# A change to a kernel

A Trainium2 kernel in Tile. Each change is traced through the code before it is run; then its result is given, and at the end why.

## The inputs

From the reference program:

~~~python
D_MODEL = 2048
BATCH = 1
SEQ = 512
DEPTH = 1
GMLP_CHUNK = 128
GMLP_GROUPS = 4
GMLP_GROUP_DIM = 128
GMLP_WIDTH = GMLP_GROUPS * GMLP_GROUP_DIM
DN_HEADS = 8
DN_HEAD_DIM = 128
DN_WIDTH = DN_HEADS * DN_HEAD_DIM
DN_CONV = 4
DN_CHUNK = 64
XA_HEADS = 4
XA_HEAD_DIM = 128
XA_WIDTH = XA_HEADS * XA_HEAD_DIM
N_MEM = 256
MIX_WIDTH = GMLP_WIDTH + DN_WIDTH + XA_WIDTH
EPS = 1e-6
SEG_WIDTHS = (GMLP_WIDTH, GMLP_WIDTH, GMLP_WIDTH,
              DN_WIDTH, DN_WIDTH, DN_WIDTH, DN_WIDTH, DN_HEADS, DN_HEADS,
              XA_WIDTH, XA_WIDTH)
IN_WIDTH = sum(SEG_WIDTHS)
SPLIT_POINTS = tuple(sum(SEG_WIDTHS[:i + 1]) for i in range(len(SEG_WIDTHS) - 1))
CHUNK = 64
Q_BLOCK = 128
HEAD_DIM = 128
D_MIX = D_MODEL
D_SB = D_MIX // 2
D_CH = D_MIX - D_SB
N_HEADS_SB = D_SB // HEAD_DIM
N_HEADS_CH = D_CH // HEAD_DIM
LEFT_CHUNKS = 8
BAND = LEFT_CHUNKS + 1
REL_CLIP = 256
N_REL = REL_CLIP + CHUNK
D_IN = 4 * D_SB + 4 * D_CH
NORM_EPS = 1e-6
NEG_BIG = -1e30
def setup_inputs(seed=0):
    out = dict(first_inputs(seed))
    for name, value in second_inputs(seed + 1).items():
        if name != "x":
            out[name + "_2"] = value
    return out
def setup_inputs(seed=0):
    import zlib
    import numpy as np
    out = dict(_drawn_inputs(seed))
    spreads = {}
    factors = {'gmlp_ln_g': 4.169,
     'gmlp_ln_b': 3.996,
     'gmlp_bs': 3.055,
     'mem_norm_g': 8.0,
     'norm_g_2': 6.546,
     'q_norm_g_2': 8.0,
     'k_norm_g_2': 8.0,
     'rel_bias_2': 8.0}
    for name, (base, spread) in spreads.items():
        noise = np.random.default_rng([zlib.crc32(name.encode()), seed]).standard_normal(out[name].shape)
        drawn = base * np.exp(spread * noise) if base else spread * noise
        out[name] = __import__('jax').numpy.asarray(drawn.astype(out[name].dtype))
    for name, factor in factors.items():
        out[name] = (out[name] * factor).astype(out[name].dtype)
    return out
~~~

## The kernel

This version passes the check below. Parts that the changes do not touch are left out, as marked.

~~~python
import math
import numpy as np
import concourse.bass as bass
import concourse.tile as tile
from concourse import mybir
F32 = mybir.dt.float32
F32R = mybir.dt.float32r
AF = mybir.ActivationFunctionType
ALU = mybir.AluOpType
AX = mybir.AxisListType
P = 128
S = 512
D = 2048
KT = D // P
TB = S // P
M = 256
MB = M // P
EPS = 1e-6
HD = 128
SCALE = HD ** -0.5
C_GU, C_GV, C_GZ, C_DQ, C_DK, C_DV, C_DZ = 0, 512, 1024, 1536, 2560, 3584, 4608
C_AB, C_CQ, C_CZ = 5632, 5648, 6160
NB = 2
# ... lines 24 to 31 left out
B_SQ, B_SK, B_SV, B_SG, B_CQ, B_CK, B_CV, B_CG = (1024 * _i for _i in range(8))
class Ctx:
    pass
class Task:
    def __init__(self, gen, ready):
        self.gen, self.ready, self.done = gen, ready, False
class Flow:
    def __init__(self):
        self.t, self.tasks, self.at = 0.0, [], {}
    def spawn(self, gen, delay=0.0):
        t = Task(gen, self.t + delay)
        self.tasks.append(t)
        return t
    def _step(self, task):
        try:
            pe, delay = next(task.gen)
            self.t += pe
            task.ready = self.t + delay
        except StopIteration:
            task.done = True
            self.tasks.remove(task)
    def main(self, ns):
        self.t += ns
        for task in list(self.tasks):
            if task.ready <= self.t:
                self._step(task)
    def join(self, *tasks):
        while not all(t.done for t in tasks):
            ready = [t for t in self.tasks if t.ready <= self.t]
            if ready:
                for t in ready:
                    self._step(t)
            else:
                self.t = min(t.ready for t in self.tasks)
    def mark(self, key, delay):
        self.at[key] = self.t + delay
    def after(self, *keys):
        while not all(k in self.at and self.t >= self.at[k] for k in keys):
            yield 0.0, 200.0
def split(nc, hi, lo, src, scale=None, lo_engine=None):
    e = lo_engine or nc.vector
    if scale is None:
        nc.scalar.copy(hi, src)
        e.tensor_tensor(lo, src, hi.bitcast(F32), op=ALU.subtract)
    else:
        nc.scalar.activation(hi, src, AF.Copy, scale=scale)
        e.scalar_tensor_tensor(lo, src, scale, hi.bitcast(F32), op0=ALU.mult, op1=ALU.subtract)
class Weights:
    def __init__(self, nc, raw, hl, ahead):
        self.nc, self.raw, self.hl, self.ahead = nc, raw, hl, ahead
        self.src, self.done, self.made, self.count = [], {}, 0, 0
    def add(self, ap):
        self.src.append(ap)
    def prep(self, upto):
        nc = self.nc
        while self.made < min(upto, len(self.src)):
            i = self.made
            r = self.raw.tile([P, 1024], F32, name=f"wr{i}", tag="wr")
            nc.sync.dma_start(r, self.src[i])
            hi = self.hl.tile([P, 1024], F32R, name=f"wh{i}", tag="wh")
            lo = self.hl.tile([P, 1024], F32R, name=f"wl{i}", tag="wl")
            nc.scalar.copy(hi, r)
            e = nc.gpsimd if i > 16 and i % 2 else nc.vector
            e.tensor_tensor(lo, r, hi.bitcast(F32), op=ALU.subtract)
            self.done[i] = (hi, lo)
            self.made += 1
    def next(self):
        i = self.count
        self.count += 1
        self.prep(i + 1 + self.ahead)
        return self.done.pop(i)
def emit(tc, I, O, dbg=None):
    nc = tc.nc
    from contextlib import ExitStack
    with ExitStack() as st:
        c = Ctx()
        c.nc, c.tc, c.dbg, c.flow = nc, tc, dbg or {}, Flow()
        c.const = st.enter_context(tc.tile_pool(name="const", bufs=1))
        c.act = st.enter_context(tc.tile_pool(name="act", bufs=1))
        raw = st.enter_context(tc.tile_pool(name="wraw", bufs=3))
        hl = st.enter_context(tc.tile_pool(name="whl", bufs=4))
        c.ps = st.enter_context(tc.tile_pool(name="ps", bufs=2, space=bass.MemoryType.PSUM))
        c.dram = st.enter_context(tc.tile_pool(name="dram", bufs=2, space=bass.MemoryType.DRAM))
# ... lines 115 to 118 left out
        c.Ah = [c.act.tile([P, S], F32R, name=f"Ah{k}") for k in range(KT)]
        c.Al = [c.act.tile([P, S], F32R, name=f"Al{k}") for k in range(KT)]
        c.Mt = c.act.tile([P, KT, S], F32, name="Mt")
# ... lines 122 to 126 left out
def dump(c, name, ap, idx=None):
    if name in c.dbg:
        dst = c.dbg[name] if idx is None else c.dbg[name][idx]
        c.nc.scalar.dma_start(dst, ap)
def pool(c, name, bufs):
    return c.tc.tile_pool(name=name, bufs=bufs, reuse_waits="tile")
def ptile(c, tag, name):
    return c.ps.tile([P, 512], F32, name=name, tag=tag)
def constants(c, I):
    nc, p = c.nc, c.const
    c.cols = p.tile([P, 4, KT], F32, name="cols")
    nc.scalar.dma_start(c.cols, I["gcols"])
    c.ident = p.tile([P, P], F32, name="ident")
    nc.gpsimd.dma_start(c.ident, I["consts"][:, 0])
    c.ones = p.tile([P, 1], F32, name="ones")
    nc.gpsimd.memset(c.ones, 1.0)
    c.neg_half = p.tile([P, 16], F32, name="neg_half")
    nc.gpsimd.memset(c.neg_half, -0.5)
    c.row = p.tile([P, S], F32, name="row")
    c.rx = p.tile([P, TB], F32, name="rx")
    c.rI = p.tile([P, P], F32R, name="rI")
    nc.gpsimd.tensor_copy(c.rI, c.ident)
def chunk_constants(c, I, p):
    nc = c.nc
    c.c1 = p
    c.mi = p.tile([P, 64], F32, name="mi")
    nc.scalar.dma_start(c.mi, I["consts"][:, 5, 0:64])
    c.rM1 = p.tile([P, P], F32R, name="rM1")
    c.fold = p.tile([P, 16], F32, name="fold")
    nc.scalar.dma_start(c.fold, I["consts"][:, 9, 0:16])
def rsqrt_small(c, out, in_, eps):
    nc = c.nc
    n = 1
    for d in in_.shape[1:]:
        n *= d
    nc.vector.tensor_scalar(out, in_, eps, None, op0=ALU.add)
    h = c.neg_half[:, :n]
    if len(out.shape) == 3:
        h = h.rearrange("p (a b) -> p a b", a=out.shape[1])
    nc.gpsimd.tensor_tensor(out, out, h, op=ALU.pow)
def split_col(c, p, name, col, n):
    nc = c.nc
    t = p.tile([P, 2, n], F32R, name=name, tag="colsplit", bufs=2)
    nc.vector.tensor_copy(t[:, 0], col)
    nc.vector.tensor_tensor(t[:, 1], col, t[:, 0].bitcast(F32), op=ALU.subtract)
    return t
def row_of(c, out, t, n):
    nc = c.nc
    for b in range(n):
        for i in range(2):
            nc.tensor.matmul(out[:, b * P:(b + 1) * P], lhsT=t[:, i, b:b + 1].to_broadcast([P, P]), rhs=c.rI,
                             start=(i == 0), stop=(i == 1))
def mm3(nc, out, lhs, rhs, start, stop, **kw):
    nc.tensor.matmul(out, lhsT=lhs[0], rhs=rhs[0], start=start, stop=False, **kw)
    nc.tensor.matmul(out, lhsT=lhs[0], rhs=rhs[1], start=False, stop=False, **kw)
    nc.tensor.matmul(out, lhsT=lhs[1], rhs=rhs[0], start=False, stop=stop, **kw)
def cut(pair, sl):
    return pair[0][:, sl], pair[1][:, sl]
def split_tiles(c, p, tag, name, src, n=S, scale=None, bufs=None):
    hi = p.tile([P, n], F32R, name=name + "h", tag=tag + "h", bufs=bufs)
    lo = p.tile([P, n], F32R, name=name + "l", tag=tag + "l", bufs=bufs)
    if len(src.shape) == 3:
        split(c.nc, *(t.rearrange("p (b t) -> p b t", b=src.shape[1]) for t in (hi, lo)), src, scale=scale)
    else:
        split(c.nc, hi, lo, src, scale=scale)
    return hi, lo
def feature(c, rhs_h=None, rhs_l=None, n=S, q=None, after=None):
    rhs_h, rhs_l = rhs_h or c.Ah, rhs_l or c.Al
    q = ptile(c, "m", f"f{c.w.count}") if q is None else q
    for half in range(2):
        wh, wl = c.w.next()
        for kk in range(8):
            k = half * 8 + kk
            mm3(c.nc, q, cut((wh, wl), slice(kk * 128, kk * 128 + 128)), (rhs_h[k], rhs_l[k]), k == 0, k == KT - 1)
            if after:
                after(k)
            c.flow.main(3 * n / 2.4 + 10)
    return q
TAGS = [["x", "x", "m", "m"], ["sc", "sc", "o", "o"]]
# ... lines 206 to 208 left out
    def run(ws, j0):
        for b in range(blocks):
            for n, w in enumerate(ws):
                for kk in range(2):
                    k = 2 * (j0 + n) + kk
                    mm3(c.nc, q[b], cut((lhs_h[k], lhs_l[k]), slice(b * P, b * P + P)),
                        cut(w, slice(kk * 512, kk * 512 + 512)), k == 0, k == KT - 1)
                    c.flow.main(650)
            if each and j0 + len(ws) == 8:
                each(b, q[b])
# ... lines 219 to 227 left out
def first_block(c, I):
    nc, tc, flow = c.nc, c.tc, c.flow
    c.kd = c.dram.tile([P, 4, M], F32, name="kmem", tag="kmem", bufs=1)
    c.vd = c.dram.tile([P, MB, 512], F32, name="vmem", tag="vmem", bufs=1)
    with pool(c, "c1", 1) as c1:
        chunk_constants(c, I, c1)
        with pool(c, "mem", 1) as p:
            memory(c, I, p)
        delta(c, I)
    c.nga = 2
    with pool(c, "gm", 2) as p:
        gates(c, I, p)
# ... lines 240 to 262 left out
def memory(c, I, p):
    nc, flow = c.nc, c.flow
    mh = [p.tile([P, M], F32R, name=f"mh{k}") for k in range(KT)]
    ml = [p.tile([P, M], F32R, name=f"ml{k}") for k in range(KT)]
# ... lines 267 to 275 left out
    acc = p.tile([P, S], F32, name="macc")
    rs = p.tile([P, MB], F32, name="mrs")
    row = p.tile([P, M], F32, name="mrow_s")
    def stats():
        for g in range(8):
            t = p.tile([P, S], F32, name=f"msq{g}", tag="sq", bufs=4)
            nc.scalar.activation(t, c.M[8 + g], AF.Square, scale=D ** -0.5)
            nc.gpsimd.tensor_copy(acc, t) if g == 0 else nc.gpsimd.tensor_tensor(acc, acc, t, op=ALU.add)
            yield 0, 800
        nc.gpsimd.tensor_tensor(acc[:, 0:M], acc[:, 0:M], acc[:, M:], op=ALU.add)
        yield 0, 10000
        q = ptile(c, "x", "mss")
        for b in range(MB):
            nc.tensor.matmul(q[:, b:b + 1], lhsT=acc[:, b * P:(b + 1) * P], rhs=c.ones, start=True, stop=True)
        rsqrt_small(c, rs, q[:, 0:MB], EPS)
        t = split_col(c, p, "mcs", rs, MB)
# ... lines 292 to 306 left out
    def each(b, q):
        if b == 0:
            flow.join(st)
            for i in range(4):
                t = p.tile([P, M], F32, name=f"mk{i}", tag="mk", bufs=2)
                nc.vector.tensor_tensor(t, qs[i], row, op=ALU.mult)
                nc.sync.dma_start(c.kd[:, i], t)
                dump(c, "mk", t, i)
        t = p.tile([P, 512], F32, name=f"mv{b}", tag="mv", bufs=2)
        nc.vector.tensor_scalar(t, q, rs[:, b:b + 1], None, op0=ALU.mult)
        nc.sync.dma_start(c.vd[:, b], t)
# ... lines 318 to 320 left out
def token_norm(c, I, p):
    nc, flow = c.nc, c.flow
    acc = p.tile([P, S], F32, name="xacc")
    for k in range(KT):
# ... lines 325 to 328 left out
        t = p.tile([P, S], F32, name=f"xsq{k}", tag="sq", bufs=4)
        nc.scalar.activation(t, c.M[k], AF.Square, scale=D ** -0.5)
        nc.gpsimd.tensor_copy(acc, t) if k == 0 else nc.gpsimd.tensor_tensor(acc, acc, t, op=ALU.add)
    flow.mark("x", 0)
    yield 0, 5000
    q = ptile(c, "x", "xss")
    for b in range(TB):
        nc.tensor.matmul(q[:, b:b + 1], lhsT=acc[:, b * P:(b + 1) * P], rhs=c.ones, start=True, stop=True)
    rsqrt_small(c, c.rx, q[:, 0:TB], EPS)
    t = split_col(c, p, "xcs", c.rx, TB)
# ... lines 339 to 343 left out
def decay_weights(c, I, p):
    nc = c.nc
    w = p.tile([P, KT, 32], F32, name="abw")
    nc.gpsimd.memset(w, 0.0)
    nc.scalar.dma_start(w[:, :, 0:16], I["w_ab"])
    nc.gpsimd.tensor_tensor(w[:, :, 0:16], w[:, :, 0:16], c.cols[:, 1].unsqueeze(2).to_broadcast([P, KT, 16]), op=ALU.mult)
    return w
def decay_projection(c, w, norm):
    nc = c.nc
    q = ptile(c, "m", "ab")
    for i in range(4):
        for g in range(4):
            k = 4 * i + g
            nc.tensor.matmul(q[g * 32:g * 32 + 32], lhsT=w[:, k], rhs=c.M[k], start=(i == 0), stop=(i == 3), tile_position=(0, g * 32))
        c.flow.main(900)
    c.flow.join(norm)
    c.ab = c.M[0]
    nc.vector.tensor_tensor(c.ab, q, c.row, op=ALU.mult)
NT = 3
def decay(c, I):
    nc = c.nc
    q = ptile(c, "x", "abT")
    for b in range(TB):
        nc.tensor.matmul(q[:, b * 16:(b + 1) * 16], lhsT=c.ab[:, b * P:(b + 1) * P], rhs=c.fold, start=True, stop=True)
    q3 = q[:, 0:TB * 16].rearrange("p (b f) -> p b f", b=TB)
    n = [P, TB, 8]
    small = c.M[1][:, 0:8 * TB * 8].rearrange("p (a b f) -> p a b f", a=8, b=TB)
    cc = c.Mt[:, 2:4].rearrange("p a (b i) -> p (a b) i", b=4)[:, 0:5]
    nc.sync.dma_start(cc[:, 0:4], I["consts"][:, 1:5])
    nc.sync.dma_start(cc[:, 4], I["consts"][:, 8])
    nc.gpsimd.tensor_copy(c.rM1, cc[:, 1])
    a, e, u, d, ru, l, g = (small[:, i] for i in range(7))
    rows = small[:, 7, 0:2]
    nc.sync.dma_start(rows, I["ab_rows"].partition_broadcast(P))
    nc.vector.tensor_tensor(a, q3[:, :, 0:8], rows[:, 0:1].to_broadcast(n), op=ALU.add)
    c.beta = c.c1.tile(n, F32, name="beta")
    nc.scalar.activation(c.beta, q3[:, :, 8:16], AF.Sigmoid)
    nc.scalar.activation(e, a, AF.Abs)
    nc.scalar.activation(e, e, AF.Exp, scale=-1.0)
    nc.vector.tensor_scalar(u, e, 1.0, None, op0=ALU.add)
    nc.vector.tensor_scalar(d, u, -1.0, None, op0=ALU.add)
# ... lines 385 to 390 left out
    al = small[:, 7, 2:3]
    nc.scalar.activation(al, rows[:, 1:2], AF.Exp)
    nc.vector.scalar_tensor_tensor(g, l, -1.0, al.to_broadcast(n), op0=ALU.mult, op1=ALU.mult)
    dump(c, "g", g)
    dump(c, "beta", c.beta)
    c.gh = c.c1.tile(n, F32R, name="gh")
    c.gl = c.c1.tile(n, F32R, name="gl")
    nc.vector.tensor_copy(c.gh, g)
    nc.vector.tensor_tensor(c.gl, g, c.gh.bitcast(F32), op=ALU.subtract)
    c.convw = c.c1.tile([P, 24, 4], F32, name="convw")
    nc.sync.dma_start(c.convw, I["convw"])
    c.dng = c.c1.tile([P, 1], F32, name="dng")
# ... lines 403 to 406 left out
    for i in range(5):
        nc.tensor.matmul(q4[:, i], lhsT=cc[:, i], rhs=g, start=True, stop=True)
    c.eg = c.c1.tile([P, 5, TB, 8], F32, name="eg")
    nc.scalar.activation(c.eg, q4, AF.Exp)
    c.flow.mark("decay", 0)
    yield 450, 0
def delta_decays(c, s):
# ... lines 414 to 418 left out
    for j in range(NB):
        h = s.hb + j
        Gh = p.tile(n4, F32R, name=f"Gh{h}", tag="Gh", bufs=1)
        Gl = p.tile(n4, F32R, name=f"Gl{h}", tag="Gl", bufs=1)
        nc.gpsimd.tensor_tensor(Gh, mi, c.gh.bitcast(F32)[:, :, h:h + 1].to_broadcast(n4), op=ALU.mult)
        nc.gpsimd.tensor_tensor(Gl, mi, c.gl.bitcast(F32)[:, :, h:h + 1].to_broadcast(n4), op=ALU.mult)
        yield 0, 5000
        q = ptile(c, "x", f"df{h}")
        q4 = q[:, 0:256].rearrange("p (b i) -> p b i", b=TB)
        nc.tensor.matmul(q4, lhsT=c.rM1, rhs=Gh, start=True, stop=False)
        nc.tensor.matmul(q4, lhsT=c.rM1, rhs=Gl, start=False, stop=True)
        e = p.tile(n4, F32, name=f"E{h}", tag="E", bufs=3)
        nc.scalar.activation(e, q4, AF.Exp)
        nc.gpsimd.tensor_tensor(e, e, mi, op=ALU.mult)
        s.E.append(e)
        yield 250, 1500
    c.flow.mark(("E", s.hb), 1000)
def chunks(t):
    return t.rearrange("p (b a i) -> p b a i", b=TB, a=2)
def conv(c, p, t, y, out):
    nc = c.nc
    q = scaled_feature(c, p)
    nc.scalar.activation(y, q, AF.Copy, scale=c.convw[:, t, 3:4])
    for s in (1, 2, 3):
        nc.vector.scalar_tensor_tensor(y[:, s:], q[:, :S - s], c.convw[:, t, 3 - s:4 - s], y[:, s:],
                                       op0=ALU.mult, op1=ALU.add)
    nc.scalar.activation(out, chunks(y) if len(out.shape) == 4 else y, AF.Silu)
def delta_features(c, s, tasks):
    nc, p, flow, hb = c.nc, s.p, c.flow, s.hb
    s.KQ = []
    s.AI = p.tile([P, 2, NB, TB, 64], F32, name=f"AI{hb}", tag="AI")
    s.sc = p.tile([P, 7, NB, TB], F32, name=f"sc{hb}", tag="scal")
    for j in range(NB):
        kq = p.tile([P, TB, 4, 64], F32, name=f"kq{hb + j}", tag="kq", bufs=2 * NB)
# ... lines 453 to 464 left out
    for j in range(NB):
        h = hb + j
        v = p.tile([P, S], F32, name=f"v{h}", tag="t", bufs=NT)
# ... lines 468 to 473 left out
def delta_keys(c, s):
# ... lines 475 to 478 left out
    for j in range(NB):
# ... lines 480 to 485 left out
        junk = p.tile([P, P], F32, name=f"jk{h}", tag="r")
        for b in range(TB):
            nc.scalar.activation(junk, q[:, b * P:(b + 1) * P], AF.Square, accum_out=ss[:, b:b + 1])
        nc.vector.tensor_scalar(ss, ss, EPS, None, op0=ALU.add)
        nc.gpsimd.tensor_tensor(rk, ss, c.neg_half[:, 0:TB], op=ALU.pow)
        bt = c.beta[:, :, h]
        nc.vector.tensor_tensor(kds, rk, c.eg[:, 1, :, h], op=ALU.mult)
# ... lines 493 to 495 left out
        kd = p.tile([P, TB, P], F32, name=f"kd{h}", tag="kd", bufs=2 * NB)
# ... lines 497 to 500 left out
        for m, f in enumerate((sA, rk)):
            nc.gpsimd.tensor_tensor(AI[:, m, j], s.E[j], f.unsqueeze(2).to_broadcast(n4), op=ALU.mult)
        yield 900, 0
        pair_products(c, s, j, 0, "kk")
        yield 500, 0
    NU = NB * TB
    AI3 = AI[:, 0].rearrange("p h t i -> p (h t) i")
    d1 = c.dram.tile([4, NU, 32, 32], F32, name=f"d1_{hb}", tag="d1")
    d2 = c.dram.tile([4, NU, 32, 32], F32, name=f"d2_{hb}", tag="d2")
# ... lines 510 to 512 left out
    A = c.Mt[0:4 * NU, 0:2].rearrange("p a (j i) -> p (a j) i", i=32)
    X = c.Mt[0:4 * NU, 2:4].rearrange("p a (j i) -> p (a j) i", i=32)
    tmp = p.tile([4 * NU, 512], F32, name=f"it{hb}", tag="it", bufs=1)
    nc.sync.dma_start(A, d1.rearrange("a u j i -> (a u) j i"))
    nc.gpsimd.memset(X, 0.0)
    nc.gpsimd.memset(X.rearrange("p a b -> p (a b)")[:, ::33], 1.0)
    DA, DX = (bass.AP(t.tensor, t.offset, [t.ap[0], [16 * 33, 2], [32, 16], [1, 16]]) for t in (A, X))
    for j in range(15):
# ... lines 521 to 524 left out
    U, V = X[:, 0:16, 16:], A[:, 16:, 0:16]
    for m in range(0, 16, 2):
        n = [4 * NU, 2, 16, 16 - m]
        t = tmp[:, 0:32 * (16 - m)].rearrange("p (m i j) -> p m i j", m=2, i=16)
        nc.vector.tensor_tensor(t, X[:, m:m + 2, m:16].unsqueeze(2).to_broadcast(n),
                                A[:, m:16, 16:].rearrange("p j i -> p i j").unsqueeze(1).to_broadcast(n), op=ALU.mult)
        nc.vector.tensor_reduce(V[:, m:m + 2], t, axis=AX.X, op=ALU.add, negate=True)
    for i in range(0, 16, 2):
        n = [4 * NU, 16, 2, i + 2]
# ... lines 534 to 538 left out
    s.TT = p.tile([P, NB, TB, 64], F32, name=f"TT{hb}", tag="TT")
    T3 = s.TT.rearrange("p h t i -> p (h t) i")
    nc.gpsimd.memset(s.TT, 0.0)
    for u, pr, co in quarters:
        nc.sync.dma_start(T3[pr, :, co], d2[u].rearrange("u j i -> j u i"))
    TU = p.tile([P, NU, 32], F32, name=f"TU{hb}", tag="TU", bufs=1)
    nc.vector.transpose(TU, T3[:, :, 0:32])
    yield 0, INV
    W = p.tile([P, NU, 32], F32, name=f"iw{hb}", tag="iw", bufs=1)
    q = ptile(c, "x", f"i1_{hb}")[:, 0:NU * 32].rearrange("p (u i) -> p u i", u=NU)
    halves = [(slice(a * 64, a * 64 + 32), slice(a * 64 + 32, a * 64 + 64)) for a in range(2)]
    for a, (lo, hi) in enumerate(halves):
        for u in range(NU):
            nc.tensor.matmul(q[hi, u], lhsT=AI3[lo, u, 32:64], rhs=TU[lo, u], start=True, stop=True,
                             tile_position=(a * 64, a * 64 + 32))
    for lo, hi in halves:
# ... lines 555 to 557 left out
    for a, (lo, hi) in enumerate(halves):
        for u in range(NU):
            nc.tensor.matmul(q[lo, u], lhsT=W[hi, u], rhs=T3[hi, u, 32:64], start=True, stop=True,
                             tile_position=(a * 64 + 32, a * 64))
    for lo, hi in halves:
# ... lines 563 to 566 left out
def pair_products(c, s, j, m, name):
    nc, kq = c.nc, s.KQ[j]
    q = ptile(c, "x", f"{name}{s.hb + j}")[:, 0:256].rearrange("p (b i) -> p b i", b=TB)
    for b in range(TB):
        for a in range(2):
            nc.tensor.matmul(q[a * 64:a * 64 + 64, b], lhsT=kq[:, b, 3 * a], rhs=kq[:, b, (3 * a, 1 + a)[m]], start=True, stop=True)
    nc.vector.tensor_tensor(s.AI[:, m, j], s.AI[:, m, j], q, op=ALU.mult)
def delta_queries(c, s):
# ... lines 575 to 597 left out
def delta_scan(c, s, before):
# ... lines 599 to 602 left out
    KQ, NV, TT, AI, KD = s.KQ, s.NV, s.TT, s.AI, s.KD
    PO = [ptile(c, "o", f"po{hb + j}") for j in range(NB)]
    ot = [p.tile([P, TB, P], F32, name=f"ot{hb + j}", tag="ot", bufs=NB) for j in range(NB)]
    state = [None] * NB
    for n in range(8):
# ... lines 608 to 610 left out
        for j in range(NB):
# ... lines 612 to 614 left out
            if n:
                nc.tensor.matmul(q[j][:, 0:128], lhsT=KQ[j][:, b, 2 * a:2 * a + 2], rhs=state[j], start=True, stop=True)
                rt = p.tile([P, P], F32, name=f"r{h}_{n}", tag="r")
                nc.vector.scalar_tensor_tensor(rt[pa], q[j][pa, 0:128], c.eg[pa, 0, b, h:h + 1], r[j], op0=ALU.mult, op1=ALU.add)
# ... lines 619 to 621 left out
        for j in range(NB):
            h = hb + j
            nc.tensor.matmul(q[j][pa, 128:256], lhsT=TT[pa, j, b], rhs=r[j], start=True, stop=True)
            t = p.tile([P, P], F32, name=f"vn{h}_{n}", tag="vn")
            nc.vector.tensor_scalar(t[pa], q[j][pa, 128:256], s.sc[pa, 4, j, b:b + 1], None, op0=ALU.mult)
            vn.append(t[pa])
        yield 110 * NB, LAT
        for j in range(NB):
            h = hb + j
            if n < 7:
                nc.tensor.matmul(q[j][:, 256:384], lhsT=KD[j][pa, b], rhs=vn[j], start=True, stop=True)
                t = p.tile([P, P], F32, name=f"s{h}_{n}", tag="s", bufs=2 * NB)
                if n:
# ... lines 635 to 638 left out
        for j in range(NB):
            h = hb + j
            w = PO[j][po, b * P:(b + 1) * P]
            nc.tensor.matmul(w, lhsT=AI[pa, 1, j, b], rhs=vn[j], start=True, stop=True)
            if n:
                nc.scalar.copy(ot[j][po, b], q[j][po, 0:128])
# ... lines 645 to 648 left out
    f = p.tile([P, 2, NB, TB], F32, name=f"of{hb}", tag="of")
    for j in range(NB):
        junk = p.tile([P, P], F32, name=f"oj{hb + j}", tag="r")
# ... lines 652 to 663 left out
        nc.scalar.activation(chunks(c.M[4 + h]), chunks(q)[:, :, ::-1], AF.Copy, scale=c.dng)
        dump(c, "ob", c.M[4 + h], h)
        yield 430, 0
LAT = 2200
INV = 52000
CONV = 11000
CONVQ = 11000
OT = 7000
def gates(c, I, p):
    nc, flow = c.nc, c.flow
    xk = c.Mt[:, 12:14].rearrange("p a (h m) -> p (a h) m", m=M)
    xv = c.Mt[:, 14:16]
    nc.sync.dma_start(xk, c.kd)
    nc.sync.dma_start(xv, c.vd)
    c.km = [p.tile([P, 4, M], F32R, name=f"km{i}", bufs=1) for i in "hl"]
    c.vm = [p.tile([P, MB, 512], F32R, name=f"vm{i}", bufs=1) for i in "hl"]
    split(nc, *c.km, xk)
    split(nc, *c.vm, xv)
    tasks = []
    for h in range(4):
        q = split_tiles(c, p, "xq", f"xq{h}", scaled_feature(c, p, SCALE))
        tasks.append(flow.spawn(cross_attention(c, h, p, q, tasks[-1] if tasks else None), 2500))
    s = gmlp(c, I, p)
    for h in range(4):
        flow.join(tasks[h])
        gate(c, p, 12 + h)
    gate(c, p, 10)
    flow.join(s)
    gate(c, p, 11)
    for k in range(KT):
        split(nc, c.Ah[k], c.Al[k], c.M[k])
        dump(c, "mix", c.M[k], k)
def gate(c, p, k):
    nc = c.nc
    t = scaled_feature(c, p)
    nc.scalar.activation(t, t, AF.Silu)
    nc.vector.tensor_tensor(c.M[k], c.M[k], t, op=ALU.mult)
def cross_attention(c, h, p, qhl, before):
    nc = c.nc
    while before and not before.done:
        yield 0, 300
    pr = p.tile([P, TB, M], F32, name=f"xp{h}", tag="xp", bufs=1)
    st = p.tile([P, 3, TB], F32, name=f"xs{h}", tag="xs")
    km = (c.km[0][:, h], c.km[1][:, h])
    for u in range(2):
        q = ptile(c, "x", f"xs{h}_{u}")
        q3 = q.rearrange("p (b m) -> p b m", b=2)
        for v in range(2):
            mm3(nc, q3[:, v], cut(qhl, slice((2 * u + v) * P, (2 * u + v + 1) * P)), km, True, True)
        nc.vector.tensor_reduce(st[:, 0, 2 * u:2 * u + 2], q3, axis=AX.X, op=ALU.max, negate=True)
        for v in range(2):
            b = 2 * u + v
            nc.scalar.activation(pr[:, b], q3[:, v], AF.Exp, bias=st[:, 0, b:b + 1], accum_out=st[:, 1, b:b + 1])
        yield 650, 0
    nc.vector.reciprocal(st[:, 2], st[:, 1])
    nc.vector.tensor_tensor(pr, pr, st[:, 2].unsqueeze(2).to_broadcast([P, TB, M]), op=ALU.mult)
    yield 0, 6000
    th = []
    for m in range(MB):
        q = ptile(c, "x", f"xt{h}_{m}")
        for b in range(TB):
            nc.tensor.transpose(q[:, b * P:(b + 1) * P], pr[:, b, m * P:(m + 1) * P], c.ident)
        th.append(split_tiles(c, p, "xt", f"xt{h}_{m}", q))
        yield 430, 0
    yield 0, 2000
    y = ptile(c, "x", f"xy{h}")
    for m in range(MB):
        mm3(nc, y, tuple(v[:, m, h * P:(h + 1) * P] for v in c.vm), th[m], m == 0, m == MB - 1)
    nc.vector.tensor_copy(c.M[12 + h], y)
    dump(c, "oc", c.M[12 + h], h)
    yield 1300, 0
def gmlp(c, I, p):
    nc, flow = c.nc, c.flow
    ws = p.tile([P, 4, P], F32, name="gws", bufs=1)
    nc.sync.dma_start(ws, I["gws"])
    for g in range(4):
        nc.gpsimd.affine_select(ws[:, g], ws[:, g], pattern=[[1, P]], compare_op=ALU.is_ge, fill=0.0, base=0, channel_multiplier=-1)
    bs = p.tile([P, 4, P], F32, name="gbs", bufs=1)
    nc.sync.dma_start(bs, I["gbs"].partition_broadcast(P))
    ln = p.tile([P, 2, 512], F32, name="gln", bufs=1)
    nc.sync.dma_start(ln, I["gln"].partition_broadcast(P))
    for g in range(4):
        gate(c, p, g)
    v = p.tile([P, TB, 512], F32, name="gv", bufs=1)
    st = p.tile([P, TB, 6], F32, name="gst", bufs=1)
    mv = p.tile([P, TB, 2], F32, name="gmv", bufs=1)
    rs = p.tile([P, TB], F32, name="grs", bufs=1)
    def each(b, q):
        nc.scalar.activation(v[:, b], q, AF.Gelu_apprx_tanh, scale=c.rx[:, b:b + 1])
        nc.vector.bn_stats(st[:, b], v[:, b])
        nc.vector.bn_aggr(mv[:, b], st[:, b])
        rsqrt_small(c, rs[:, b:b + 1], mv[:, b, 1:2], EPS)
        nc.vector.tensor_scalar(v[:, b], v[:, b], mv[:, b, 0:1], rs[:, b:b + 1], op0=ALU.subtract, op1=ALU.mult)
        nc.gpsimd.tensor_tensor(v[:, b], v[:, b], ln[:, 0], op=ALU.mult)
        nc.gpsimd.tensor_tensor(v[:, b], v[:, b], ln[:, 1], op=ALU.add)
    def mix():
        for g in range(4):
            q = ptile(c, "x", f"gs{g}")
            for b in range(TB):
                nc.tensor.matmul(q[:, b * P:(b + 1) * P], lhsT=v[:, b, g * P:(g + 1) * P], rhs=ws[:, g], start=True, stop=True)
            n = [P, TB, P]
            t = p.tile(n, F32, name=f"gs{g}", tag="gt")
            nc.vector.tensor_tensor(t, q.rearrange("p (b t) -> p b t", b=TB), bs[:, g:g + 1].to_broadcast(n), op=ALU.add)
            nc.gpsimd.tensor_tensor(c.M[g], c.M[g], t.rearrange("p b t -> p (b t)"), op=ALU.mult)
            yield 950, 500
    token_group(c, c.Ah, c.Al, TB, 1, each=each)
    return flow.spawn(mix(), 11000)
def boundary(c, I, p):
    nc, flow = c.nc, c.flow
    g1, g1sq = c.cols[:, 3], p.tile([P, KT], F32, name="g1sq", bufs=1)
    nc.vector.tensor_tensor(g1sq, g1, g1, op=ALU.mult)
    acc = c.acc
    xs = []
    def load():
        if len(xs) < KT:
            xs.append(p.tile([P, S], F32, name=f"bx{len(xs)}", tag="bx"))
            nc.sync.dma_start(xs[-1], I["xT"][:, len(xs) - 1])
    def operand(k):
        if k < KT - 1:
            split(nc, c.Ah[k], c.Al[k], c.M[k], scale=c.cols[:, 2, k:k + 1])
    for k in range(3):
        load()
    for k in range(KT):
        load()
        q = feature(c, after=operand if k == KT - 1 else None)
        x = xs[k]
        nc.vector.tensor_tensor(x, x, q, op=ALU.add)
        nc.vector.tensor_scalar(c.M[k], x, g1[:, k:k + 1], None, op0=ALU.mult)
        if k == KT - 1:
            split(nc, c.Ah[k], c.Al[k], c.M[k], scale=c.cols[:, 2, k:k + 1])
        nc.scalar.activation(x, x, AF.Square, scale=D ** -0.5)
        if k:
            nc.gpsimd.tensor_tensor(acc[:, 0], acc[:, 0], x, op=ALU.add)
            nc.vector.scalar_tensor_tensor(acc[:, 1], x, g1sq[:, k:k + 1], acc[:, 1], op0=ALU.mult, op1=ALU.add)
        else:
            nc.gpsimd.tensor_copy(acc[:, 0], x)
            nc.vector.tensor_scalar(acc[:, 1], x, g1sq[:, k:k + 1], None, op0=ALU.mult)
        nc.sync.dma_start(c.y[k], c.M[k])
    m1, m2, r1, r12 = (c.r[:, i] for i in range(4))
    def rest():
        q = ptile(c, "o", "bss")
        for i in range(2):
            for b in range(TB):
                nc.tensor.matmul(q[:, i * TB + b:i * TB + b + 1], lhsT=acc[:, i, b * P:(b + 1) * P], rhs=c.ones, start=True, stop=True)
        rsqrt_small(c, r1, q[:, 0:TB], EPS)
        nc.vector.tensor_tensor(m2, q[:, TB:2 * TB], r1, op=ALU.mult)
        nc.vector.tensor_tensor(m2, m2, r1, op=ALU.mult)
        rsqrt_small(c, r12, m2, EPS)
        nc.vector.tensor_tensor(r12, r12, r1, op=ALU.mult)
        cols = [split_col(c, c.c2, f"bcs{i}", r, TB) for i, r in enumerate((r1, r12))]
        yield 1700, 7000
        for tag, row, t in zip(("o", "sc"), (c.row1, c.row), cols):
            q = ptile(c, tag, f"brow{tag}")
            row_of(c, q, t, TB)
            nc.vector.tensor_copy(row, q)
        yield 860, 0
    return flow.spawn(rest(), 9000)
def second_block(c, I, O):
    nc, tc, flow = c.nc, c.tc, c.flow
    c.y = c.dram.tile([KT, P, S], F32, name="y", tag="y", bufs=1)
    with pool(c, "c2", 1) as c2:
        c.c2 = c2
        c.r = c2.tile([P, 4, TB], F32, name="br")
        c.acc = c2.tile([P, 2, S], F32, name="bacc")
        c.row1 = c.acc[:, 0]
        with pool(c, "bd", 4) as p:
            rest = boundary(c, I, p)
        c.rest = [rest]
        attention(c, I, rest)
        output(c, O)
def attention(c, I, rest):
    nc, tc, flow = c.nc, c.tc, c.flow
    with pool(c, "b2", 2) as p:
        cc = p.tile([P, 4, P], F32, name="cc2", tag="gt")[:, 0:2]
        nc.sync.dma_start(cc, I["consts"][:, 6:8])
        c.rneg = p.tile([P, 3, P], F32R, name="rneg", bufs=1)
        nc.vector.tensor_copy(c.rneg[:, 0:2], cc[:, 0:2])
        nc.vector.tensor_scalar(c.rneg[:, 2], cc[:, 0], 1e30, None, op0=ALU.mult)
        gqk = p.tile([P, 3], F32, name="gqk", bufs=1)
        nc.sync.dma_start(gqk[:, 0:2], I["gqk"])
        nc.vector.scalar_tensor_tensor(gqk[:, 2:3], gqk[:, 0:1], SCALE, gqk[:, 1:2], op0=ALU.mult, op1=ALU.mult)
        c.gqk = gqk[:, 2:3]
        c.qkv = [c.dram.tile([4, P, TB, 512], F32, name=f"qkv{i}", tag=f"qkv{i}", bufs=1) for i in range(3)]
        tasks = []
        for h in range(8):
            if h % 4 == 0:
                token_columns(c, p, 2, h // 4)
            if h >= 2:
                flow.join(tasks[h - 2])
            v = load_columns(c, p, 2, h)
            q = split_tiles(c, p, "q", f"sq{h}", scaled_feature(c, p, SCALE))
            k = split_tiles(c, p, "k", f"sk{h}", scaled_feature(c, p))
            tasks.append(flow.spawn(stick_breaking(c, p, h, q, k, split_values(c, p, h, v), tasks[-1] if tasks else rest), 3500))
        for g in (2, 3):
            for i in (1, 0, 2):
                token_columns(c, p, i, g, i < 2)
            for h in range(4 * g, 4 * g + 4):
                tasks.append(flow.spawn(band_attention(c, I, p, h - 8, tasks[-1])))
        for k in range(KT):
            flow.join(tasks[k])
            gate(c, p, k)
        for k in range(KT):
            split(nc, c.Ah[k], c.Al[k], c.M[k])
def output(c, O):
    nc = c.nc
    with pool(c, "fin", 4) as p:
        ys = []
        def load():
            k = len(ys)
            if k < KT:
                ys.append(p.tile([P, S], F32, name=f"fy{k}", tag="fy"))
                nc.sync.dma_start(ys[k], c.y[k])
                nc.gpsimd.tensor_tensor(ys[k], ys[k], c.row1, op=ALU.mult)
        for k in range(3):
            load()
        for k in range(KT):
            load()
            q = feature(c)
            nc.vector.tensor_tensor(ys[k], ys[k], q, op=ALU.add)
            nc.sync.dma_start(O["out"][k * P:(k + 1) * P], ys[k])
def scaled_feature(c, p, scale=None):
    nc = c.nc
    q = feature(c)
    t = p.tile([P, S], F32, name=f"sf{c.w.count}", tag="ga", bufs=c.nga)
    if scale is None:
        nc.vector.tensor_tensor(t, q, c.row, op=ALU.mult)
    else:
        nc.vector.scalar_tensor_tensor(t, q, scale, c.row, op0=ALU.mult, op1=ALU.mult)
    return t
def token_columns(c, p, i, g, norm=False):
    nc = c.nc
    def each(b, q):
        c.flow.join(*c.rest)
        t = p.tile([P, 512], F32, name=f"tc{i}{g}_{b}", tag="ga", bufs=c.nga)
        nc.vector.tensor_scalar(t, q, c.r[:, 3, b:b + 1], None, op0=ALU.mult)
        if norm:
            t3 = t.rearrange("p (h d) -> p h d", h=4)
            sq = p.tile([P, 512], F32, name=f"tq{i}{g}_{b}", tag="gt")
            m = p.tile([P, 2, 4], F32, name=f"tm{i}{g}_{b}", tag="tm")
            nc.scalar.activation(sq, t, AF.Square, scale=HD ** -0.5)
            nc.vector.tensor_reduce(m[:, 0], sq.rearrange("p (h d) -> p h d", h=4), axis=AX.X, op=ALU.add)
            rsqrt_small(c, m[:, 1], m[:, 0], EPS)
            nc.vector.tensor_tensor(t3, t3, m[:, 1].unsqueeze(2).to_broadcast([P, 4, HD]), op=ALU.mult)
        nc.sync.dma_start(c.qkv[i][g, :, b], t)
    token_group(c, c.Ah, c.Al, TB, 0, each=each)
def load_columns(c, p, i, h):
    r = p.tile([P, TB, P], F32, name=f"lc{i}_{h}", tag=f"lc{i}", bufs=1)
    c.nc.sync.dma_start(r, c.qkv[i][h // 4, :, :, h % 4 * P:(h % 4 + 1) * P])
    return r
def split_values(c, p, h, r):
    vh = p.tile([P, TB, P], F32R, name=f"vh{h}", tag="vh")
    vl = p.tile([P, TB, P], F32R, name=f"vl{h}", tag="vl")
    split(c.nc, vh, vl, r)
    return vh, vl
def stick_breaking(c, p, h, q, k, v, before):
    nc = c.nc
    while before and not before.done:
        yield 0, 300
    groups = ((2, 3), (1,), (0,))
    Z, ZG, T, sps, W = {}, {}, {}, {}, {}
    for g, tag, spare in zip(groups, ("sc", "sc", "o"), ("gt", "gt", "wl")):
        n = sum(S - b * P for b in g)
        zg = ZG[g[0]] = ptile(c, tag, f"sz{h}_{g[0]}")[:, :n]
        t = T[g[0]] = p.tile([P, S], F32, name=f"st{h}_{g[0]}", tag=spare)[:, :n]
        o = 0
        for b in g:
            Z[b] = zg[:, o:o + S - b * P]
            mm3(nc, Z[b], cut(k, slice(b * P, b * P + P)), cut(q, slice(b * P, S)), o == 0, False, skip_group_check=True)
            o += S - b * P
        nc.scalar.activation(t, zg, AF.Abs)
        nc.scalar.activation(t, t, AF.Exp, scale=-1.0)
    for g in groups:
        n = sum(S - b * P for b in g)
        t, zg = T[g[0]], ZG[g[0]]
        nc.scalar.activation(t, t, AF.Ln, bias=1.0)
        nc.vector.scalar_tensor_tensor(t, zg, 0.0, t, op0=ALU.max, op1=ALU.add)
        o = 0
        for b in g:
            nc.gpsimd.affine_select(t[:, o:o + P], t[:, o:o + P], pattern=[[1, P]], compare_op=ALU.is_gt, fill=0.0, base=0, channel_multiplier=-1)
            o += S - b * P
        sp = split_tiles(c, p, f"sp{g[0]}", f"sp{h}_{g[0]}", t, n, bufs=1)
        o = 0
        for b in g:
            sps[b] = cut(sp, slice(o, o + S - b * P))
            o += S - b * P
    def weights(g):
        n = sum(S - b * P for b in g)
        for b in g:
            z = Z[b]
            nc.tensor.matmul(z[:, 0:P], lhsT=c.rI, rhs=c.rneg[:, 2], start=False, stop=False, skip_group_check=True)
            for i in range(2):
                nc.tensor.matmul(z, lhsT=c.rneg[:, 0], rhs=sps[b][i], start=False, stop=(b == TB - 1 and i == 1), skip_group_check=True)
            for b2 in range(b + 1, TB):
                o = (b2 - b) * P
                for i in range(2):
                    nc.tensor.matmul(z[:, o:], lhsT=c.rneg[:, 1], rhs=sps[b2][i], start=False, stop=(b2 == TB - 1 and i == 1),
                                     skip_group_check=True)
        w = p.tile([P, S], F32, name=f"sw{h}_{g[0]}", tag="gt")[:, :n]
        nc.scalar.activation(w, ZG[g[0]], AF.Exp)
        w = split_tiles(c, p, "w", f"sw{h}_{g[0]}", w, n)
        o = 0
        for b in g:
            W[b] = cut(w, slice(o, o + S - b * P))
            o += S - b * P
    def product(b):
        mm3(nc, y[:, b * P:], (v[0][:, b], v[1][:, b]), W[b], b == TB - 1, b == 0, skip_group_check=True)
    y = ptile(c, "o", f"sy{h}")
    yield 4900, SB[0]
    weights(groups[0])
    yield 800, SB[1]
    weights(groups[1])
    yield 1500, SB[2]
    product(3)
    product(2)
    weights(groups[2])
    yield 2800, SB[3]
    product(1)
    yield 500, 0
    product(0)
    nc.vector.tensor_copy(c.M[h], y)
    yield 650, 0
BD = (1500, 4000, 2500, 4500)
SB = (8500, 2000, 2000, 4000)
def blocks(t):
    return t.rearrange("p (b t) -> p b t", b=TB)
def band_attention(c, I, p, h, before):
    nc = c.nc
    while not before.done:
        yield 0, 300
    if h % 4 == 0:
        c.band = [load_columns(c, p, i, 8 + h) for i in range(2)]
        yield 0, 4000
    qk = c.band
    bias = p.tile([P, 512], F32, name=f"cb{h}", tag="cb", bufs=1)
    src = I["rel"]
    nc.sync.dma_start(bias, bass.AP(src.tensor, src.offset + h * 640, [[1, P], [1, 512]]))
    nc.vector.memset(bias[64:128, 448:512], -1e30)
    pair = []
    for i, tag in ((1, "k"), (0, "q")):
        z = ptile(c, "sc", f"c{tag}T{h}")
        for b in range(TB):
            nc.tensor.transpose(z[:, b * P:(b + 1) * P], qk[i][:, b], c.ident)
        pair.append(split_tiles(c, p, tag, f"c{tag}{h}", z if i else blocks(z)[:, :, ::-1], scale=None if i else c.gqk))
    k, q = pair
    if h % 4 < 3:
        c.band = [load_columns(c, p, i, 9 + h) for i in range(2)]
    yield 900, 4000
    v = load_columns(c, p, 2, 8 + h)
    st = p.tile([P, 3, TB], F32, name=f"cs{h}", tag="cs")
    pr = []
    for b in range(TB):
        n = (b + 1) * P
        z = ptile(c, "sc", f"csc{h}_{b}")[:, :n]
        mm3(nc, z, cut(q, slice(b * P, b * P + P)), cut(k, slice(0, n)), True, True)
        tag, m = (("sp2l", 384), ("sp2h", 384), ("sp1h", 384), ("sp0h", 512))[b]
        t = p.tile([P, m], F32, name=f"cp{h}_{b}", tag=tag, bufs=1)[:, :n]
        nc.vector.tensor_tensor(t, z, bias[:, 384 - b * P:], op=ALU.add)
        nc.vector.tensor_reduce(st[:, 0, b:b + 1], t, axis=AX.X, op=ALU.max, negate=True)
        nc.scalar.activation(t, t, AF.Exp, bias=st[:, 0, b:b + 1], accum_out=st[:, 1, b:b + 1])
        nc.vector.reciprocal(st[:, 2, b:b + 1], st[:, 1, b:b + 1])
        nc.vector.tensor_scalar(t, t, st[:, 2, b:b + 1], None, op0=ALU.mult)
        pr.append(t)
        yield 3 * n / 2.4, BD[0]
    v = split_values(c, p, 8 + h, v)
    yield 0, BD[3]
    y = ptile(c, "o", f"cy{h}")
    w = [None] * TB
    def transposed(b):
        n = S - b * P
        t = ptile(c, "sc", f"ct{h}_{b}")[:, :n]
        for u in range(b, TB):
            nc.tensor.transpose(t[:, (u - b) * P:(u - b + 1) * P], pr[u][:, b * P:(b + 1) * P], c.ident)
        w[b] = split_tiles(c, p, "w", f"cw{h}_{b}", t, n)
    def product(b):
        mm3(nc, y[:, b * P:], (v[0][:, b], v[1][:, b]), w[b], b == 0, b == TB - 1, skip_group_check=True)
    transposed(0)
    transposed(1)
    yield 800, BD[1]
    for b in range(TB):
        product(b)
        if b + 2 < TB:
            transposed(b + 2)
        yield (TB - b) * 160 + 200, BD[2] if b + 1 < TB else 0
    nc.vector.tensor_copy(blocks(c.M[8 + h]), blocks(y)[:, :, ::-1])
    yield 160, 0
def feature_tiles(w, starts):
    t = np.stack([w[:, s:s + 128] for s in starts])
    t = t.reshape(len(starts), 2, 8, P, 128).transpose(0, 1, 3, 2, 4)
    return np.ascontiguousarray(t).reshape(len(starts) * 2, P, 1024)
def token_tiles(w, starts):
    t = np.stack([w[:, s:s + 512] for s in starts])
    t = t.reshape(len(starts), 8, 2, P, 512).transpose(0, 1, 3, 2, 4)
    return np.ascontiguousarray(t).reshape(len(starts) * 8, P, 1024)
def by_partition(v):
    return np.ascontiguousarray(v.reshape(KT, P).T)
def constant_arrays():
    i = np.arange(P)
    same = (i[:, None] // 64) == (i[None] // 64)
    out = np.zeros((P, 10, P), np.float32)
    out[:, 0] = np.eye(P)
    out[:, 1] = same & (i[:, None] <= i[None])
    out[:, 2] = same & (i[:, None] > i[None])
    out[:, 3] = i[:, None] < 64
    out[:, 4] = i[:, None] >= 64
    out[:, 5, :64] = (i[:, None] % 64) <= np.arange(64)[None]
    out[:, 6] = -1.0 * (i[:, None] >= i[None])
    out[:, 7] = -1.0
    out[:, 9, :16] = (i[:, None] % 32) == np.arange(16)[None]
    out[:, 8] = np.roll(out[:, 1], 64, axis=1)
    return out
def layout(x, mem, ln_g, w_in, gmlp_ln_g, gmlp_ln_b, gmlp_ws, gmlp_bs, conv_w, dn_a_log, dn_dt_bias, dn_norm_g,
           mem_norm_g, w_mem_kv, w_out, final_g, norm_g_2, w_in_2, q_norm_g_2, k_norm_g_2, rel_bias_2, w_out_2):
    a = {}
    x, mem, w1, wm = x[0], mem[0], w_in[0], w_mem_kv[0]
    a["xT"] = x.T.reshape(KT, P, S).transpose(1, 0, 2)
    a["memT"] = mem.T.reshape(KT, P, M).transpose(1, 0, 2)
    a["gcols"] = np.stack([by_partition(v) for v in (mem_norm_g[0], ln_g[0], norm_g_2[0], final_g)], axis=1)
    a["w_mem"] = np.concatenate([feature_tiles(wm, [128 * h for h in range(4)]), token_tiles(wm, [512])])
    a["w_1f"] = feature_tiles(w1, FEAT1)
    a["w_1v"] = token_tiles(w1, [C_GV])
    a["w_1g"] = feature_tiles(w1, FEAT1B)
    a["w_1o"] = feature_tiles(w_out[0], range(0, D, 128))
    w2 = w_in_2[0]
    parts = []
    for g in range(2):
        parts.append(token_tiles(w2, [B_SV + 512 * g]))
        parts.append(feature_tiles(w2, [s + 128 * h for h in range(4 * g, 4 * g + 4) for s in (B_SQ, B_SK)]))
    for g in range(2):
        parts += [token_tiles(w2, [s + 512 * g]) for s in (B_CK, B_CQ, B_CV)]
    parts.append(feature_tiles(w2, [s + 128 * h for s in (B_SG, B_CG) for h in range(8)]))
    a["w_2"] = np.concatenate(parts)
    a["w_2o"] = feature_tiles(w_out_2[0], range(0, D, 128))
    a["gws"] = gmlp_ws[0].transpose(2, 0, 1)
    a["gbs"] = gmlp_bs[0]
    a["gln"] = np.stack([gmlp_ln_g[0], gmlp_ln_b[0]])
    a["gqk"] = np.stack([q_norm_g_2[0], k_norm_g_2[0]], axis=1)
    a["rel"] = rel_bias_2[0][:, np.clip(511 - np.arange(640), -63, 256) + 63]
    a["w_ab"] = w1[:, C_AB:C_AB + 16].reshape(KT, P, 16).transpose(1, 0, 2)
    a["ab_rows"] = np.stack([dn_dt_bias[0], dn_a_log[0]])
    a["convw"] = conv_w[0].T.reshape(24, P, 4).transpose(1, 0, 2)
    a["dng"] = dn_norm_g[0][:, None]
    a["consts"] = constant_arrays()
    return {k: np.ascontiguousarray(v) for k, v in a.items()}
def kernel(**inputs):
    import concourse.bacc as bacc
    from concourse.bass_utils import run_bass_kernel_spmd
    nc = bacc.Bacc("TRN2", target_bir_lowering=False, num_devices=1)
    arrays = layout(**{k: np.asarray(v) for k, v in inputs.items()})
    ins = {k: nc.dram_tensor("in_" + k, v.shape, mybir.dt.from_np(v.dtype), kind="ExternalInput").ap() for k, v in arrays.items()}
    out = nc.dram_tensor("out_0_dram", (D, S), F32, kind="ExternalOutput").ap()
    with tile.TileContext(nc) as tc:
        emit(tc, ins, {"out": out})
    r = run_bass_kernel_spmd(nc, [{"in_" + k: v for k, v in arrays.items()}], core_ids=[0])
    return np.ascontiguousarray(r.results[0]["out_0_dram"].T).reshape(1, S, D)
~~~

## The check

Each version is built for the chip and then run in the instruction-level simulator with its race detector on. The run must end, and the outputs must be finite and agree with the reference within bounds. A version can fail by a data race, a semaphore race, a deadlock, NaN or inf, wrong values, a read of memory that it has not written, or a refusal by the build. The simulator fills memory that was never written with NaN and refuses most reads of bytes that still belong to an earlier tile. Tile gives a tile its slot at its first write; tiles of one tag take their slots in the order in which the code first writes them, while other ready work may be reordered; a deadlock over slots is found when the kernel is built. The race detector takes semaphore waits and drains, with what follows from them, as order. Queue order serves between TensorE's matmuls and transposes, except in the row-tile case below; on another engine it does not order a compute instruction's write after an earlier compute instruction's read, whatever the distance. It also counts as data races, when nothing orders them, two engines on one PSUM bank and 32-partition quadrant, reads included; two matmuls from different row tiles of one tiling mode into one bank and quadrant; and two Pool instructions in which different Q7 cores both read or both write the same 16 partitions, the cores being counted from each operand's start partition. A wait on an engine's compute instruction covers its earlier compute instructions. Most reads of SBUF or PSUM bytes last written under another tensor's name are refused, padding included.

## Change 1, to the kernel above

~~~diff
--- before.py
+++ after.py
@@ -836,9 +836,8 @@
     with pool(c, "b2", 2) as p:
         cc = p.tile([P, 4, P], F32, name="cc2", tag="gt")[:, 0:2]
         nc.sync.dma_start(cc, I["consts"][:, 6:8])
-        c.rneg = p.tile([P, 3, P], F32R, name="rneg", bufs=1)
-        nc.vector.tensor_copy(c.rneg[:, 0:2], cc[:, 0:2])
-        nc.vector.tensor_scalar(c.rneg[:, 2], cc[:, 0], 1e30, None, op0=ALU.mult)
+        c.rneg = p.tile([P, 2, P], F32R, name="rneg", bufs=1)
+        nc.vector.tensor_copy(c.rneg, cc)
         gqk = p.tile([P, 3], F32, name="gqk", bufs=1)
         nc.sync.dma_start(gqk[:, 0:2], I["gqk"])
         nc.vector.scalar_tensor_tensor(gqk[:, 2:3], gqk[:, 0:1], SCALE, gqk[:, 1:2], op0=ALU.mult, op1=ALU.mult)
@@ -950,7 +949,6 @@
         n = sum(S - b * P for b in g)
         for b in g:
             z = Z[b]
-            nc.tensor.matmul(z[:, 0:P], lhsT=c.rI, rhs=c.rneg[:, 2], start=False, stop=False, skip_group_check=True)
             for i in range(2):
                 nc.tensor.matmul(z, lhsT=c.rneg[:, 0], rhs=sps[b][i], start=False, stop=(b == TB - 1 and i == 1), skip_group_check=True)
             for b2 in range(b + 1, TB):
@@ -959,7 +957,12 @@
                     nc.tensor.matmul(z[:, o:], lhsT=c.rneg[:, 1], rhs=sps[b2][i], start=False, stop=(b2 == TB - 1 and i == 1),
                                      skip_group_check=True)
         w = p.tile([P, S], F32, name=f"sw{h}_{g[0]}", tag="gt")[:, :n]
-        nc.scalar.activation(w, ZG[g[0]], AF.Exp)
+        nc.vector.tensor_scalar(w, ZG[g[0]], 0.0, None, op0=ALU.min)
+        nc.scalar.activation(w, w, AF.Exp)
+        o = 0
+        for b in g:
+            nc.gpsimd.affine_select(w[:, o:o + P], w[:, o:o + P], pattern=[[1, P]], compare_op=ALU.is_gt, fill=0.0, base=0, channel_multiplier=-1)
+            o += S - b * P
         w = split_tiles(c, p, "w", f"sw{h}_{g[0]}", w, n)
         o = 0
         for b in g:
~~~

### Trace

1. The diff, hunk by hunk.
- Hunk 1, `attention`: `c.rneg` (pool b2, `bufs=1`, F32R) shrinks from `[P, 3, P]` to `[P, 2, P]`; the copy becomes `tensor_copy(c.rneg, cc)`; the 1e30 plane is dropped.
- Hunk 2, `weights`: the matmul `z[:, 0:P]` with `c.rI` and `c.rneg[:, 2]` is removed. PSUM tags "sc" and "o".
- Hunk 3, `weights`: the ScalarE Exp from PSUM becomes a VectorE `min` from `ZG[g[0]]` into `w` (tag "gt", F32), an in-place Exp, and one GpSimd `affine_select` per block.

2. `c.rneg` shape and writers. `cc` is `[:, 0:2]` of a `[P, 4, P]` tile, so `[128, 2, 128]`, the shape of the new `c.rneg`. The DMA of `consts[:, 6:8]` fills both planes of `cc`, and the copy fills all of `c.rneg`. The remaining readers are `c.rneg[:, 0]` and `c.rneg[:, 1]`; no printed line reads plane 2. The tile is 512 bytes a partition smaller. `cc` loses one reader, so its "gt" slot frees no later than before.

3. What PSUM holds. `mm3(nc, Z[b], cut(k, ...), cut(q, slice(b * P, S)), ...)` puts key s = bP + p on partition p and query t = bP + j on column j. `t` becomes softplus(z), and the first `affine_select` keeps j − p > 0 in the diagonal block. With `rneg[:, 0][i, m] = -(i >= m)`, output partition m receives −Σ over i ≥ m of sp[i, j], and `rneg[:, 1] = -1` subtracts all keys of later blocks. For s < t the exponent is z − softplus(z) − Σ of later softplus terms, which is log sigmoid(z) minus non-negative terms, hence at most 0.

4. Does the new mask equal the old one? The old term was `rI`ᵀ · `rneg[:, 2]` = −1e30 where p ≥ j, giving Exp = 0 there. The new select has `pattern=[[1, P]]`, `channel_multiplier=-1`, `base=0`, `is_gt`: it keeps j − p > 0 and fills 0.0 where p ≥ j. The set is the same, diagonal included. At kept positions the old term added sums of zeros, so its removal changes no value.

5. Offsets by hand. Group (2, 3): n = 256 + 128 = 384; b = 2 selects `w[:, 0:128]`, o becomes 256; b = 3 selects `w[:, 256:384]`. `Z[2]` is `zg[:, 0:256]` and `Z[3]` is `zg[:, 256:384]`, so both diagonal blocks are hit. Group (1,): n = 384, select on 0:128. Group (0,): n = 512, select on 0:128. The later loop that cuts `W[b]` resets `o = 0` itself. All slices lie within n.

6. Can Exp overflow at masked positions? Where p ≥ j, every sp[i, j] with i ≥ p was zeroed by the earlier select, and later blocks cover only `z[:, o:]` with o ≥ 128, so PSUM holds the raw score z, which can be large since `norm_g_2` is scaled by 6.546. `tensor_scalar(w, ZG[g[0]], 0.0, None, op0=ALU.min)` caps it at 0 before Exp, so Exp lies in [0, 1] and the select then overwrites it. No inf is formed even on the way. At kept positions the cap only trims a rounding excess above 0, which moves the weight toward its true bound of 1.

7. Accumulation bits after the removal. The Trainium skill page "PSUM — Partial Sum Buffer" states that a first matmul clears the written bits over the whole bank on the quadrants it writes, that later ones overwrite where the bit is clear and add where it is set, and warns that a second first matmul in the same bank and quadrant breaks an open group. In group (2, 3) only `o == 0` starts; b = 3 overwrites columns 256:384 with its first matmul and sets their bits. The removed matmul had `start=False, stop=False`, so it neither opened nor closed anything, and all columns of `z` were already set by `mm3`. The `rneg[:, 0]` matmuls still add, and the stop flags are unchanged. The banks are separate live tiles.

8. Waits that leave with the removed matmul. It was the first TensorE write to `z` after the ScalarE `Abs` read and the VectorE `max` read of `zg`. The next write is now `matmul(z, lhsT=c.rneg[:, 0], rhs=sps[b][i])`. Its `rhs` comes from `split_tiles(..., t, n)`, which reads `t` after the `scalar_tensor_tensor` that read `zg`, which follows Ln, Exp and Abs on `t`. The data chain alone places that write after both PSUM reads, besides the write-after-read edge on the tile.

9. The new VectorE read of PSUM. It has one tensor input in PSUM, fp32, an immediate scalar and an SBUF output: legal. It reads after the group's last matmul through the tile dependency. No other engine then touches that bank: ScalarE now reads SBUF only, and `y` is another tile under "o". The tile's last accessor is now VectorE, and the next owner of the slot waits for that release.

10. The chain on `w`. VectorE writes `[:, :n]`, ScalarE reads and writes it in place, GpSimd reads and writes the diagonal slices, then `split` reads it on ScalarE and VectorE. Every byte read lies inside `[:, :n]`, written under the name `sw{h}_{g[0]}`. Each hop crosses engines on one tile, which Tile orders by semaphores. The GpSimd operands are in SBUF.

11. Pool neighbours. The two selects of group (2, 3) touch disjoint columns. Input and output start at partition 0 over 128 partitions, so core k serves partitions 16k to 16k+15 on both sides, as the Trainium skill page "GPSIMD Engine Reference" describes. The other printed Pool work in this block, the selects on `t` and the `pow` in `rsqrt_small`, also starts at partition 0. No two cores share 16 partitions.

12. Slots of "gt", two buffers. Order per head: `st_2`, `st_1`, `sw_2`, `sw_1`, `sw_0`. `sw_2` needs `st_2` released by its split into "sp2"; `sw_1` needs `st_1` or `sw_2` released; `sw_0` needs one earlier `w` split into "wh"/"wl". No tile is added. The first write of `w` moves from ScalarE to VectorE. Does this close a cycle? The releases that `sw_0` waits for are the splits of `sw_2` and `sw_1`; the split of `sw_1` needs a "wl" slot, held by `st_0` and by the `lo` of `sw_2`; `st_0` frees after its split into "sp0", which precedes `weights` in the code. Every release depends only on instructions written earlier, the new selects included. `token_group` is partly left out; the `tq` tiles of tag "gt" in `token_columns` keep their place in the code order.

13. Weighing. Mask, offsets, flags and slots all close on printed lines. The riskiest new access is Exp over unmasked raw scores in the diagonal blocks, and `tensor_scalar(w, ZG[g[0]], 0.0, None, op0=ALU.min)` closes it. The version is expected to pass.

Verdict before the run: it passes the check (chance of passing: 91 in 100).

### Result

The version passed the check.

## Why change 1 passed

A near version produced NaN or inf:

~~~text
NonfiniteError: dt.float32@sz0_2_8159_set:[[512, 128], [1, 384]]_acted has 323 nonfinite elements, 0.6571451822916667%
~~~

From that version to this one:

~~~diff
--- before.py
+++ after.py
@@ -958,5 +958,6 @@
                                      skip_group_check=True)
         w = p.tile([P, S], F32, name=f"sw{h}_{g[0]}", tag="gt")[:, :n]
-        nc.scalar.activation(w, ZG[g[0]], AF.Exp)
+        nc.vector.tensor_scalar(w, ZG[g[0]], 0.0, None, op0=ALU.min)
+        nc.scalar.activation(w, w, AF.Exp)
         o = 0
         for b in g:
~~~

The rule comes from the code. The removed matmul added `c.rneg[:, 2]`, -1e30 where p ≥ j, before Exp. Without it the diagonal blocks hold the raw score at masked positions: the first `affine_select` has zeroed every softplus term with row ≥ column, and later blocks add only into `z[:, o:]` with o ≥ 128. The new `affine_select` on `w` runs after Exp, too late to stop an overflow. `nc.vector.tensor_scalar(w, ZG[g[0]], 0.0, None, op0=ALU.min)` caps the exponent at 0 first; at kept positions the exponent is already at most 0 up to rounding.

The near version ran `nc.scalar.activation(w, ZG[g[0]], AF.Exp)` straight from PSUM. Its message names `sz0_2`, the score tile of head 0, group (2, 3), with 384 columns, and 323 nonfinite of 128 × 384 = 49152 elements. These likely lie among the 2 × 8256 = 16512 masked positions. The message does not name the instruction; it is likely this Exp, since the other Exp of the group has `scale=-1.0` on an absolute value and cannot overflow. The same line stood in the original kernel, protected by the -1e30 matmul.

The simulator stopped at the activation. Whether the later select would have overwritten every inf on a chip: not run.

The trace in hindsight. Step 6 decided it: it found the raw score at masked positions and closed the overflow with the `min` line, which the near version's message supports. Steps 4 and 5 supplied the matching mask and the offsets 0 and 256.

Step 12 is false in "`sw_0` waits for are the splits of `sw_2` and `sw_1`": with two buffers `sw_0` needs one free "gt" slot, and the split of `sw_2` frees it. The no-cycle finding stands.

Step 11 is false in "The other printed Pool work in this block, the selects on `t` and the `pow` in `rsqrt_small`": `Weights.prep` also puts the subtraction for `lo` on GpSimd for odd `i` above 16. That subtraction runs on whole 128-partition tiles from partition 0, so the finding of step 11 stands.

Step 6 took the size of the scores from the factor 6.546 without computing it; the 323 nonfinite elements confirm it. Step 12 rested partly on the left-out `token_group`; the pass settles the slot order in the build and simulator.

To carry over. When an additive mask before Exp is replaced by a select after Exp, work out what the masked positions now hold and check that a line bounds them before the Exp.
